# A change to a kernel

A Trainium2 kernel in Tile. Each change is traced through the code before it is run; then its result is given, and at the end why.

## The inputs

From the reference program:

~~~python
D_MODEL = 1024
BATCH = 1
SEQ = 2048
DEPTH = 1
N_MIXERS = 3
EPS = 1e-6
CONV_WIDTH = 3
E_CONV = 2 * D_MODEL
HEAD_DIM = 64
ATT_HEADS = D_MODEL // HEAD_DIM
E_ATT = ATT_HEADS * HEAD_DIM
DILATION_PATTERNS = ((128, 1), (512, 4), (2048, 16))
N_DIL_GROUPS = len(DILATION_PATTERNS)
ATT_BLOCK = 128
REL_BUCKETS = 32
REL_MAX_DIST = 2048
NEG_INF = -1e30
E_SSM = D_MODEL
SSM_GROUP = 16
SSM_GROUPS = E_SSM // SSM_GROUP
SSM_STATE = 64
DT_MIN = 0.001
DT_MAX = 0.1
kernel_name = 'hybrid_conv_dilattn_s5_adaln_trunk'
_drawn_inputs = setup_inputs
def setup_inputs(seed: int = 0) -> dict:
    key = jax.random.key(seed)
    ks = iter(jax.random.split(key, 64))
    def nrm(shape, scale):
        return jax.random.normal(next(ks), shape, jnp.float32) * scale
    D = D_MODEL
    inp = {}
    inp['x'] = nrm((BATCH, SEQ, D), 1.0)
    inp['c'] = nrm((BATCH, D), 1.0)
    inp['rel_bias'] = nrm((REL_BUCKETS, N_DIL_GROUPS * ATT_HEADS), 0.1)
    inp['final_g'] = 1.0 + nrm((D,), 0.01)
    def ada(prefix):
        inp[prefix + 'ada_w'] = nrm((D, 3 * D), 0.5 * D ** -0.5)
        inp[prefix + 'ada_b'] = nrm((3 * D,), 0.01)
    def conv_layer(prefix):
        ada(prefix)
        inp[prefix + 'w_in'] = nrm((D, 4 * E_CONV), D ** -0.5)
        inp[prefix + 'conv_w'] = nrm((CONV_WIDTH, E_CONV), CONV_WIDTH ** -0.5)
        inp[prefix + 'conv_b'] = nrm((E_CONV,), 0.01)
        inp[prefix + 'w_out'] = nrm((E_CONV, D), E_CONV ** -0.5)
    conv_layer('l0_')
    ada('l1_')
    inp['l1_w_in'] = nrm((D, (3 * N_DIL_GROUPS + 1) * E_ATT), D ** -0.5)
    inp['l1_w_out'] = nrm((E_ATT, D), E_ATT ** -0.5)
    ada('l2_')
    inp['l2_w_in'] = nrm((D, 2 * E_SSM), D ** -0.5)
    inp['l2_log_dt'] = jax.random.uniform(next(ks), (SSM_GROUPS,), jnp.float32, math.log(DT_MIN), math.log(DT_MAX))
    inp['l2_lambda_re'] = -0.5 + nrm((SSM_GROUPS, SSM_STATE), 0.01)
    inp['l2_lambda_im'] = math.pi * jnp.arange(SSM_STATE, dtype=jnp.float32)[None, :] + nrm((SSM_GROUPS, SSM_STATE), 0.01)
    inp['l2_b_re'] = nrm((SSM_GROUPS, SSM_STATE, SSM_GROUP), (2 * SSM_GROUP) ** -0.5)
    inp['l2_b_im'] = nrm((SSM_GROUPS, SSM_STATE, SSM_GROUP), (2 * SSM_GROUP) ** -0.5)
    inp['l2_c_re'] = nrm((SSM_GROUPS, SSM_GROUP, SSM_STATE), SSM_STATE ** -0.5)
    inp['l2_c_im'] = nrm((SSM_GROUPS, SSM_GROUP, SSM_STATE), SSM_STATE ** -0.5)
    inp['l2_d_skip'] = nrm((E_SSM,), 1.0)
    inp['l2_w_glu'] = nrm((E_SSM, E_SSM), E_SSM ** -0.5)
    inp['l2_b_glu'] = nrm((E_SSM,), 0.01)
    inp['l2_w_out'] = nrm((E_SSM, D), E_SSM ** -0.5)
    conv_layer('l3_')
    return inp
def setup_inputs(seed=0):
    import zlib
    import numpy as np
    out = dict(_drawn_inputs(seed))
    spreads = {}
    factors = {'final_g': 35.599, 'l0_ada_b': 5.339, 'l0_conv_b': 26.422}
    for name, (base, spread) in spreads.items():
        noise = np.random.default_rng([zlib.crc32(name.encode()), seed]).standard_normal(out[name].shape)
        drawn = base * np.exp(spread * noise) if base else spread * noise
        out[name] = jnp.asarray(drawn.astype(out[name].dtype))
    for name, factor in factors.items():
        out[name] = (out[name] * factor).astype(out[name].dtype)
    return out
~~~

## The kernel

This version passes the check below.

~~~python
from contextlib import ExitStack
import concourse.bass as bass
import concourse.tile as tile
from concourse import mybir
from concourse.masks import make_identity
from concourse._compat import with_exitstack
F32 = mybir.dt.float32
F32R = mybir.dt.float32r
AF = mybir.ActivationFunctionType
ALU = mybir.AluOpType
P = 128
EPS = 1e-6
@with_exitstack
def trunk_kernel(ctx: ExitStack, tc: tile.TileContext, x, c, final_g, ada_w, ada_b,
                 w_in, conv_w, conv_b, w_out, out):
    nc = tc.nc
    S, D = x.shape
    E = w_out.shape[0]
    CW = conv_w.shape[0]
    KD = D // P
    KH = KD // 2
    NJ = E // P
    CH = 512
    NH = 2
    SH = S // NH
    ST = CH // P
    NG = 2 * NJ
    U, GC, GB, Z = range(4)
    const = ctx.enter_context(tc.tile_pool(name="const", bufs=1))
    opp = ctx.enter_context(tc.tile_pool(name="opp", bufs=33))
    wp = ctx.enter_context(tc.tile_pool(name="wp", bufs=6))
    rawp = ctx.enter_context(tc.tile_pool(name="rawp", bufs=4))
    sp = ctx.enter_context(tc.tile_pool(name="sp", bufs=4))
    elp = ctx.enter_context(tc.tile_pool(name="elp", bufs=12))
    small = ctx.enter_context(tc.tile_pool(name="small", bufs=8))
    psum = ctx.enter_context(tc.tile_pool(name="psum", bufs=8, space=bass.MemoryType.PSUM))
    dram = ctx.enter_context(tc.tile_pool(name="dram", bufs=1, space=bass.MemoryType.DRAM))
    def bank():
        return psum.tile([P, 512], F32, name="ps", tag="ps")
    def raw(name="raw"):
        return rawp.tile([P, D], F32, name=name, tag="raw")
    def el(name):
        return elp.tile([P, CH + CW - 1], F32, name=name, tag="el")
    def op(name, dt=F32R):
        return opp.tile([P, 2, CH], dt, name=name, tag="op")
    c_sb = const.tile([P, KD], F32, name="c_sb")
    nc.sync.dma_start(c_sb, c.rearrange("b (p r) -> (b p) r", p=P))
    sc = const.tile([P, KD], F32, name="sc")
    nc.scalar.activation(sc, c_sb, AF.Silu)
    ident = const.tile([P, P], F32, name="ident")
    make_identity(nc, ident)
    ones = const.tile([P, P], F32, name="ones")
    nc.vector.memset(ones, 1.0)
    ones_r = const.tile([P, P], F32R, name="ones_r")
    nc.vector.tensor_copy(ones_r, ones)
    nhalf = const.tile([P, 1], F32, name="nhalf")
    nc.vector.memset(nhalf, -0.5)
    tails = const.tile([P, NJ, CW - 1], F32, name="tails")
    nc.vector.memset(tails, 0.0)
    scale1 = const.tile([P, KD], F32, name="scale1")
    shift = const.tile([P, KD], F32, name="shift")
    cpar = const.tile([P, NJ, CW + 1], F32, name="cpar")
    y_d = dram.tile([NJ, P, S], F32, name="y_d")
    h_d = dram.tile([2, KD, P, CH], F32, name="h_d")
    gate_d = dram.tile([2, P, 512], F32, name="gate_d")
    op_d = [None] + [dram.tile([7, KH, P, 2, CH], F32, name=f"op_d{i}") for i in range(1, 4)]
    acc_d = dram.tile([S // P, P, D], F32, name="acc_d")
    def warm_up(ps, a, n):
        for _ in range(n):
            nc.tensor.matmul(ps[:, :a.shape[1]], lhsT=a[:, :P], rhs=a, start=True, stop=True)
    def in_order(mark):
        last = {}
        for i in nc.cur_bb.bb.instructions[mark:]:
            if i.engine in last:
                tc.add_manual_dep(i, last[i.engine].name, mybir.DependencyInfo(
                    mybir.DependencyClass.NoSync, mybir.DependencyReason.DATA), reason="in_order")
            last[i.engine] = i
    def square_sum(src, scratch):
        ss = small.tile([P, 1], F32, name="ss", tag="ss")
        nc.scalar.activation(scratch, src, AF.Square, scale=float(D) ** -0.5, accum_out=ss)
        return ss
    def rstd(ss):
        ms = small.tile([P, 1], F32, name="ms", tag="ms")
        nc.gpsimd.tensor_scalar_add(ms, ss, EPS)
        rs = small.tile([P, 1], F32, name="rs", tag="rs")
        nc.gpsimd.tensor_tensor(rs, ms, nhalf, ALU.pow)
        return rs
    def load_x(ci):
        xs = []
        for t in range(ci * ST, (ci + 1) * ST):
            a = op("xn", F32)
            nc.sync.dma_start(a.rearrange("p h n -> p (h n)"), x[t * P:(t + 1) * P, :])
            xs.append(a)
        return xs
    def rstds(xs):
        return [rstd(square_sum(a, op("sq", F32))) for a in xs]
    def scale_x(xs, rss, on_act=False):
        for a, rs in zip(xs, rss):
            if on_act:
                nc.scalar.mul(a, a, rs)
            else:
                nc.vector.tensor_scalar_mul(a, a, rs)
    def turn_x(xns, k):
        tp = bank()
        for t in range(ST):
            turn_one(tp, xns, k, t)
        return tp
    def turn_one(tp, xns, k, t):
        nc.tensor.transpose(tp[:, t * P:(t + 1) * P], xns[t][:, k // KH, k % KH * P:(k % KH + 1) * P], ident)
    def make_h(a, tp, k):
        nc.scalar.activation(a, tp, AF.Identity, bias=shift[:, k:k + 1], scale=scale1[:, k:k + 1])
    def split(src, hi, lo, eng):
        nc.scalar.copy(hi, src)
        eng.tensor_sub(lo, src, hi.bitcast(F32))
    def split_op(src, eng=nc.vector):
        t = op("b")
        split(src, t[:, 0], t[:, 1], eng)
        return t
    ada_v = ada_w.rearrange("(p r) (t n) -> p r t n", p=P, t=3)
    MC = 2 * P
    AR = 2
    def mod_start(k):
        m = sp.tile([P, 2, MC], F32, name="mod", tag="sp")
        nc.gpsimd.memset(m, 0.0)
        nc.gpsimd.dma_start(m[0:1], ada_b.rearrange("(o t n) -> o t n", o=1, t=3)[:, 0:2, k * P:k * P + MC])
        return m
    def load_ada(k):
        tiles = []
        for r in range(0, KD, AR):
            a = op("ada", F32).rearrange("p r (t n) -> p r t n", t=2)
            for t in range(2):
                nc.sync.dma_start(a[:, :, t, :], ada_v[:, r:r + AR, t, k * P:k * P + MC])
            tiles.append(a)
        return tiles
    def mod_sum(m, tiles, lo, hi):
        for i, a in list(enumerate(tiles))[lo:hi]:
            for r in range(AR):
                nc.vector.scalar_tensor_tensor(m, a[:, r], sc[:, i * AR + r:i * AR + r + 1], m, ALU.mult, ALU.add)
    def mod_turn(m, tiles, k):
        ps = bank()
        cols = slice(k % 2 * P, (k % 2 + 1) * P)
        for t in range(2):
            todo = [(a[:, r, t, cols], sc[:, (KD // AR - len(tiles) + i) * AR + r:][:, :1])
                    for i, a in enumerate(tiles) for r in range(AR)] + [(m[:, t, cols], ones[:, 0:1])]
            for n, (a, b) in enumerate(todo):
                nc.tensor.matmul(ps[:, t:t + 1], lhsT=a, rhs=b, start=n == 0, stop=n == len(todo) - 1)
                if n % 2 and (t, n) != (1, len(todo) - 1):
                    yield
        nc.scalar.copy(shift[:, k:k + 1], ps[:, 0:1])
        nc.scalar.add(scale1[:, k:k + 1], ps[:, 1:2], 1.0)
        yield
    def make_gate():
        m = op("gate_m", F32).rearrange("p h n -> p (h n)")
        nc.vector.memset(m, 0.0)
        nc.sync.dma_start(m[0:1], ada_b.rearrange("(o t n) -> o t n", o=1, t=3)[:, 2, :])
        loaded = []
        for r in range(KD + 1):
            if r < KD:
                a = op("ada_g", F32).rearrange("p h n -> p (h n)")
                nc.sync.dma_start(a, ada_v[:, r, 2, :])
                loaded.append((a, r))
                yield
            if r > 0:
                a, i = loaded.pop(0)
                nc.vector.scalar_tensor_tensor(m, a, sc[:, i:i + 1], m, ALU.mult, ALU.add)
                yield
        parts = [op("m_part").rearrange("p h n -> p (h n)") for _ in range(2)]
        split(m, *parts, nc.vector)
        yield
        yield
        for h in range(2):
            ps = bank()
            for n, a in enumerate(parts):
                nc.tensor.matmul(ps, lhsT=ones_r, rhs=a[:, h * 512:(h + 1) * 512], start=n == 0, stop=n == 1)
            g = el("gate")[:, :512]
            nc.scalar.copy(g, ps)
            nc.sync.dma_start(gate_d[h], g)
            yield
    def load_conv():
        rs = []
        for h in range(E // D):
            r = op("conv", F32).rearrange("p h n -> p (h n)")
            cols = slice(h * D, (h + 1) * D)
            nc.gpsimd.dma_start(r[0:CW, :], conv_w[:, cols])
            nc.gpsimd.dma_start(r[CW:CW + 1, :], conv_b[cols].unsqueeze(0))
            rs.append(r)
        return rs
    def turn_conv(rs):
        ps = bank()
        for j in range(NJ):
            i = j % KD
            nc.tensor.transpose(ps[:, j * (CW + 1):(j + 1) * (CW + 1)], rs[j // KD][:CW + 1, i * P:(i + 1) * P],
                                ident[:CW + 1, :CW + 1])
        nc.vector.tensor_copy(cpar.rearrange("p j w -> p (j w)"), ps[:, :NJ * (CW + 1)])
    w_view = w_in.rearrange("(k p) (q j n) -> p k q j n", p=P, q=4, j=NJ)
    OPERAND = {1: "A11", 2: "A12", 3: "S4", 4: "A22", 5: "S1", 6: "S2", 7: "S3"}
    def rows(g):
        return [(q, g // 2) for q in ((GC, GB) if g % 2 else (Z, U))]
    class Weights:
        def __init__(self, hf, g):
            self.a = []
            for i in range(2):
                r = raw()
                if hf < NH:
                    q, j = rows(g)[i]
                    src = w_view[:, :, q, j, :]
                else:
                    src = y_d[(hf - NH) * KD:(hf - NH + 1) * KD, :, (2 * g + i) * P:(2 * g + i + 1) * P]
                    src = src.rearrange("j p n -> p j n")
                nc.sync.dma_start(r.rearrange("p (k n) -> p k n", k=KD), src)
                self.a.append([r[:, h * CH:(h + 1) * CH] for h in range(2)])
            self.s = {}
        def sum(self, name):
            if name[0] == "A":
                return self.a[int(name[1]) - 1][int(name[2]) - 1]
            if name in self.s:
                return self.s[name]
            (a11, a12), (a21, a22) = self.a
            if name == "S1":
                d = sp.tile([P, CH], F32, name="s1", tag="sp")
                nc.vector.tensor_add(d, a21, a22)
            elif name == "S2":
                s1 = self.sum("S1")
                d = sp.tile([P, CH], F32, name="s2", tag="sp")
                nc.vector.tensor_sub(d, s1, a11)
            elif name == "S3":
                d = a21
                nc.vector.tensor_sub(d, a11, a21)
            else:
                d = self.sum("S2")
                nc.vector.tensor_sub(d, a12, d)
            self.s[name] = d
            return d
        def operand(self, p):
            t = wp.tile([P, 2, CH], F32R, name="w", tag="w")
            split(self.sum(OPERAND[p]), t[:, 0], t[:, 1], nc.vector)
            return t
    PASSES = ((1, 0), (0, 0), (0, 1))
    EARLY = ((0, 0), (1, 0), (0, 1))
    def product(ps, w, b, first, last):
        for k in range(KH):
            for n, (i, m) in enumerate(PASSES):
                nc.tensor.matmul(ps, lhsT=w[:, i, k * P:(k + 1) * P], rhs=b[k][:, m],
                                 start=first and k == 0 and n == 0, stop=k == KH - 1 and n == 2,
                                 skip_group_check=True)
    class Mixer:
        def __init__(self, hf, j):
            self.hf, self.j = hf, j
            self.sz, self.v, self.gc, self.gb = {}, {}, {}, {}
        def finish(self):
            j = self.j
            for ci in range(2):
                v = self.v[ci]
                left = tails[:, j, :] if ci == 0 else self.v[0][:, CH:CH + 2]
                nc.gpsimd.tensor_copy(v[:, 0:2], left)
                t = el("t")[:, :CH]
                nc.scalar.activation(t, v[:, 2:], AF.Identity, bias=cpar[:, j, 3:4], scale=cpar[:, j, 2:3])
                for w in (1, 0):
                    nc.vector.scalar_tensor_tensor(t, v[:, w:CH + w], cpar[:, j, w:w + 1], t, ALU.mult, ALU.add)
                nc.gpsimd.tensor_mul(t, t, self.sz[ci])
                nc.vector.tensor_mul(t, t, self.gb[ci])
                r0 = self.hf * SH + ci * CH
                nc.sync.dma_start(y_d[j, :, r0:r0 + CH], t)
                yield
            nc.gpsimd.tensor_copy(tails[:, j, :], self.v[1][:, CH:CH + 2])
    mixers = {}
    def mixer(hf, g):
        if (hf, g // 2) not in mixers:
            mixers[hf, g // 2] = Mixer(hf, g // 2)
        return mixers[hf, g // 2]
    class Pair:
        def __init__(self, hf, g):
            self.g, self.mx = g, mixer(hf, g)
            self.ps, self.c22 = {}, None
        def target(self, p):
            name = {1: "A", 2: "A", 6: "B", 7: "D", 4: "D", 5: "C", 3: "C"}[p]
            first = name not in self.ps
            if first:
                self.ps[name] = bank()
            return self.ps[name], first
        def run(self, p, w, bops):
            ps, first = self.target(p)
            product(ps, w, bops[p], first, True)
            self.take(p, ps)
        def keep_p1(self, a, eng=None):
            self.u = a
            (eng or nc.scalar.copy)(a, self.ps["A"])
        def take_c11(self, a=None):
            mx, ps = self.mx, self.ps["A"]
            if self.g % 2 == 0:
                mx.sz[0] = el("sz")[:, :CH] if a is None else a
                nc.scalar.activation(mx.sz[0], ps, AF.Silu)
            elif a is not None:
                mx.gc[0] = a
                nc.scalar.copy(a, ps)
            else:
                nc.vector.tensor_mul(mx.v[0][:, 2:], ps, mx.v[0][:, 2:])
        def take(self, p, ps):
            mx, b = self.mx, self.g % 2
            if p == 1:
                self.keep_p1(el("u")[:, :CH])
            elif p == 6:
                nc.vector.tensor_add(self.u, ps, self.u)
            elif p in (7, 5) and self.c22 is None:
                t = el("gb" if b else "v")
                if b:
                    self.c22 = mx.gb[1] = t[:, :CH]
                else:
                    mx.v[1] = t
                    self.c22 = t[:, 2:]
                nc.vector.tensor_add(self.c22, ps, self.u)
            elif p in (7, 5):
                nc.vector.tensor_add(self.c22, ps, self.c22)
            elif p == 2:
                self.take_c11()
            elif p == 4:
                t = el("gb" if b else "v")
                if b:
                    c21 = mx.gb[0] = t[:, :CH]
                else:
                    mx.v[0] = t
                    c21 = t[:, 2:]
                nc.vector.tensor_add(c21, ps, self.u)
            else:
                nc.vector.tensor_add(self.u, ps, self.u)
                if b == 0:
                    mx.sz[1] = self.u
                    nc.scalar.activation(self.u, self.u, AF.Silu)
                else:
                    if 0 in mx.gc:
                        nc.vector.tensor_mul(mx.v[0][:, 2:], mx.gc[0], mx.v[0][:, 2:])
                    nc.vector.tensor_mul(mx.v[1][:, 2:], self.u, mx.v[1][:, 2:])
    class OutPair(Pair):
        def __init__(self, hf, g):
            self.ps = {}
            self.ts = (2 * g, 2 * g + 1)
            self.last = hf == NH + 1
            self.xa = []
            for t in self.ts:
                a = op("xa", F32)
                src = acc_d[t] if self.last else x[t * P:(t + 1) * P, :]
                nc.sync.dma_start(a.rearrange("p h n -> p (h n)"), src)
                self.xa.append(a)
        def add(self, i, h, b):
            a = self.xa[i][:, h]
            nc.vector.tensor_add(a, b, a)
        def take(self, p, ps):
            if p == 1:
                self.u = el("u")[:, :CH]
                nc.scalar.copy(self.u, ps)
            elif p == 6:
                nc.vector.tensor_add(self.u, ps, self.u)
            elif p == 7:
                self.add(1, 1, ps)
                self.add(1, 1, self.u)
            elif p == 5:
                self.add(1, 1, ps)
            elif p == 2:
                self.add(0, 0, ps)
            elif p == 4:
                self.add(1, 0, ps)
                self.add(1, 0, self.u)
                self.finish(1)
            else:
                self.add(0, 1, self.u)
                self.add(0, 1, ps)
                self.finish(0)
        def finish(self, i):
            a, t = self.xa[i], self.ts[i]
            if not self.last:
                nc.sync.dma_start(acc_d[t], a.rearrange("p h n -> p (h n)"))
                return
            parts = []
            for h in range(2):
                ss = small.tile([P, 1], F32, name="ss", tag="ss")
                nc.scalar.activation(el("sq")[:, :CH], a[:, h], AF.Square, scale=float(D) ** -0.5, accum_out=ss)
                parts.append(ss)
            nc.gpsimd.tensor_add(parts[0], parts[0], parts[1])
            rs = rstd(parts[0])
            for h in range(2):
                nc.vector.scalar_tensor_tensor(a[:, h], a[:, h], rs, fg[0][:, h], ALU.mult, ALU.mult)
                nc.sync.dma_start(out[t * P:(t + 1) * P, h * CH:(h + 1) * CH], a[:, h])
    fg = []
    ORDER = (1, 6, 7, 5, 2, 4, 3)
    EU = 3
    early = [Pair(0, g) for g in list(range(0, 2 * EU, 2)) + list(range(1, 2 * EU, 2))]
    for pr in early:
        pr.target(1)
    def load_early(k):
        r = raw()[:, :2 * EU * P]
        for i, q in enumerate((Z, GC)):
            nc.sync.dma_start(r[:, i * EU * P:(i + 1) * EU * P].rearrange("p (j n) -> p j n", j=EU),
                              w_view[:, k, q, 0:EU, :])
        return r
    def split_early(k):
        hi, lo = [wp.tile([P, 2 * EU * P], F32R, name="we", tag="w") for _ in range(2)]
        split(we.pop(k), hi, lo, nc.vector)
        wk[k] = hi, lo
    def half_block():
        ts = [op("hr", F32) for _ in range(2)]
        return [ts[k // 2][:, k % 2] for k in range(KH)]
    keep = {}
    def kept(e, name):
        if early[e].g < 2 or name == "c11" and early[e].g % 2 == 0:
            return el("keep")[:, :CH]
        if not keep.get("n", 0) % 2:
            keep["t"] = op("keep", F32)
        keep["n"] = keep.get("n", 0) + 1
        return keep["t"][:, 1 - keep["n"] % 2]
    h0, h1, t2 = [], [], []
    bops = {1: [], 2: [], 3: [], 4: [], 5: [], 6: [], 7: []}
    ada, we, wk, mods = {}, {}, {}, {}
    ON_DVE = {0: 3, 6: 2}
    def sum_mod(k, half=None):
        n = ON_DVE.get(k, KD // AR)
        lo, hi = {None: (0, n), 0: (0, n // 2), 1: (n // 2, n)}[half]
        mod_sum(mods[k], ada[k], lo, hi)
    def turn_mod(k):
        k2 = k // 2 * 2
        yield from mod_turn(mods[k2], ada[k2][ON_DVE.get(k2, KD // AR):], k)
    def turn_h0(k, new=()):
        tp = bank()
        for t in range(ST):
            turn_one(tp, x0, k, t)
            if t == 0 and k > 0:
                split_early(k)
            if t < ST - 1:
                yield
        for j in new:
            yield
            yield from turn_mod(j)
        if k % KH == 0:
            h0.extend(half_block())
        make_h(h0[k], tp, k)
        bops[1 if k < KH else 2].append(split_op(h0[k]))
        yield
    def turn_h1(k):
        tp = bank()
        for t in range(ST):
            turn_one(tp, x1, k, t)
            if t < ST - 1:
                yield
        if k % KH == 0:
            h1.extend(half_block())
        make_h(h1[k], tp, k)
        make_t(k)
        split_t(k - 1)
        yield
    def make_t(k):
        if k < KH:
            nc.vector.tensor_sub(h0[k], h1[k], h0[k])
        else:
            t2.append(el("t2")[:, :CH])
            nc.vector.tensor_sub(t2[-1], h1[k], h0[k - KH])
    def split_t(k):
        if 0 <= k < KH:
            bops[5].append(split_op(h0[k]))
        elif k >= KH:
            bops[6].append(split_op(t2[k - KH]))
    def run_all(job):
        for _ in job:
            pass
    work = [(0, g + d, p) for g in range(0, 2 * EU, 2) for p in (6, 5, 7, 4, 3) for d in range(2)]
    work += [(0, g, p) for g in range(2 * EU, NG) for p in ORDER]
    work += [(1, g, p) for g in range(NG) for p in ORDER]
    work += [(hf, g, p) for hf in (2, 3) for g in range(S // P // 2) for p in ORDER]
    sequence = list(dict.fromkeys((hf, g) for hf, g, _ in sorted(work, key=lambda w: w[:2])))
    pairs = {(0, pr.g): pr for pr in early}
    weights, ready = {}, {}
    AHEAD = 4
    def load_weights(i):
        if i < len(sequence) and sequence[i] not in weights:
            weights[sequence[i]] = Weights(*sequence[i])
    def prepare(n):
        if n >= len(work):
            return
        hf, g, p = work[n]
        i = sequence.index((hf, g))
        for d in (0, 1):
            load_weights(i + d)
        ready[n] = weights[hf, g].operand(p)
    def now(f, *args):
        f(*args)
        return
        yield
    def pause(n):
        for _ in range(n):
            yield
    mark = len(nc.cur_bb.bb.instructions)
    warm_up(early[-1].ps["A"], ones, 36)
    x0 = load_x(0)
    for k in range(0, KD, 2):
        mods[k] = mod_start(k)
    ada[0] = load_ada(0)
    we[0] = load_early(0)
    we[1] = load_early(1)
    ada[2] = load_ada(2)
    we[2] = load_early(2)
    we[3] = load_early(3)
    scale_x(x0, rstds(x0), True)
    conv = load_conv()
    first = turn_h0(0)
    for _ in range(ST - 1):
        next(first)
        warm_up(early[-1].ps["A"], ones, 3)
    sum_mod(0)
    split_early(0)
    run_all(turn_mod(0))
    run_all(first)
    run_all(turn_mod(1))
    rs1 = []
    JOBS = {
        0: lambda: [now(sum_mod, 2, 0), turn_h0(1), now(sum_mod, 2, 1)],
        1: lambda: [turn_h0(2, (2,)), turn_mod(3), now(turn_conv, conv), now(sum_mod, 4, 0)],
        2: lambda: [turn_h0(3), now(sum_mod, 4, 1), now(lambda: rs1.extend(rstds(x1[:2])))],
        3: lambda: [turn_h0(4, (4,)), turn_mod(5), now(lambda: scale_x(x1[:2], rs1[:2]))],
        4: lambda: [turn_h0(5), now(sum_mod, 6), now(lambda: rs1.extend(rstds(x1[2:]))),
                    now(lambda: scale_x(x1[2:], rs1[2:]))],
        5: lambda: [turn_h0(6, (6,)), turn_h1(0), turn_mod(7), turn_h1(1)],
        6: lambda: [turn_h0(7), turn_h1(2), turn_h1(3), turn_h1(4)],
        7: lambda: [turn_h1(5), turn_h1(6), now(prepare, 0), turn_h1(7), now(prepare, 1)],
    }
    for k in range(KD):
        if k == 0:
            ada[4] = load_ada(4)
            x1 = load_x(1)
            we[4] = load_early(4)
        elif k == 1:
            we[5] = load_early(5)
            ada[6] = load_ada(6)
        elif k == 2:
            we[6] = load_early(6)
            we[7] = load_early(7)
        elif k == 3:
            load_weights(0)
        elif k == 5:
            load_weights(1)
        jobs = JOBS[k]()
        b = bops[1 if k < KH else 2][k % KH]
        slots = [(n, e) for n in range(len(EARLY)) for e in range(2 * EU)]
        if k in (KH - 1, KH):
            slots.sort(key=lambda s: s[1])
        for n, e in slots:
            i, m = EARLY[n]
            nc.tensor.matmul(early[e].ps["A"], lhsT=wk[k][i][:, e * P:(e + 1) * P], rhs=b[:, m],
                             start=k == 0 and n == 0, stop=k % KH == KH - 1 and n == 2, skip_group_check=True)
            if k == KH - 1 and n == 2:
                early[e].keep_p1(kept(e, "p1"))
            while jobs and next(jobs[0], StopIteration) is StopIteration:
                jobs.pop(0)
        for j in jobs:
            run_all(j)
    split_t(KD - 1)
    for e, pr in enumerate(early):
        pr.take_c11(kept(e, "c11"))
    in_order(mark)
    def make_t3():
        for k in range(KH):
            nc.vector.tensor_sub(h1[k], h1[KH + k], h1[k])
            bops[7].append(split_op(h1[k]))
    def make_t4():
        for k in range(KH):
            nc.vector.tensor_sub(h0[KH + k], h0[KH + k], t2[k])
            bops[4].append(split_op(h0[KH + k]))
    def make_b22():
        for k in range(KH):
            bops[3].append(split_op(h1[KH + k]))
    def make_second():
        for ci in range(2):
            xs = load_x(2 + ci)
            yield
            yield
            for a in xs:
                scale_x([a], rstds([a]))
                yield
            yield
            for k in range(KD):
                a = el("h2")[:, :CH]
                make_h(a, turn_x(xs, k), k)
                nc.sync.dma_start(h_d[ci, k], a)
                yield
        for k in range(KH):
            (b11, b21), (b12, b22) = ab = [op("hr", F32).rearrange("p h n -> h p n") for _ in range(2)]
            for ci in range(2):
                for i in range(2):
                    nc.sync.dma_start(ab[ci][i], h_d[ci, k + i * KH])
            yield
            yield
            yield from put_operands(1, k, b11, b21, b12, b22)
    def put_operands(hf, k, b11, b21, b12, b22):
        def put(p, src):
            t = split_op(src)
            nc.sync.dma_start(op_d[hf][p - 1, k], t.bitcast(F32))
        put(1, b11)
        yield
        put(2, b21)
        yield
        put(3, b22)
        yield
        t2 = el("t2")[:, :CH]
        nc.vector.tensor_sub(b11, b12, b11)
        put(5, b11)
        yield
        nc.vector.tensor_sub(t2, b22, b11)
        put(6, t2)
        yield
        nc.vector.tensor_sub(b12, b22, b12)
        put(7, b12)
        yield
        nc.vector.tensor_sub(b21, b21, t2)
        put(4, b21)
        yield
    def make_wo():
        gate = op("gate", F32)
        nc.sync.dma_start(gate, gate_d.rearrange("h p n -> p h n"))
        for hf in (2, 3):
            for k in range(KH):
                ab = [op("wr", F32) for _ in range(2)]
                for i, a in enumerate(ab):
                    j = (hf - NH) * KD + i * KH + k
                    nc.sync.dma_start(a.rearrange("p h n -> p (h n)"), w_out[j * P:(j + 1) * P, :])
                yield
                yield
                for a in ab:
                    nc.vector.tensor_mul(a, a, gate)
                    yield
                (b11, b12), (b21, b22) = [(a[:, 0], a[:, 1]) for a in ab]
                yield from put_operands(hf, k, b11, b21, b12, b22)
    def side():
        yield from make_second()
        yield from make_gate()
    jobs = []
    for n in range(2, AHEAD):
        prepare(n)
    make_t3()
    ops = [bops, {}, {}, {}]
    last = {hf: g for hf, g in sequence}
    for n, (hf, g, p) in enumerate(work):
        prepare(n + AHEAD)
        if n == 1:
            make_t4()
        if n == 3:
            make_b22()
        if (hf, g) not in pairs:
            pairs[hf, g] = Pair(hf, g) if hf < NH else OutPair(hf, g)
        pr = pairs[hf, g]
        if (hf, g, p) == (3, 0, 1):
            fg.append(op("fg", F32))
            nc.sync.dma_start(fg[0].rearrange("p h n -> p (h n)"), final_g.partition_broadcast(P))
        pr.run(p, ready.pop(n), ops[hf])
        if (hf, g, p) == (0, 2 * EU, 1):
            jobs.append(side())
        elif (hf, g, p) == (1, 0, 1):
            jobs.append(make_wo())
        if hf < 3 and g == last[hf]:
            ops[hf + 1][p] = []
            for k in range(KH):
                t = op("b")
                nc.sync.dma_start(t.bitcast(F32), op_d[hf + 1][p - 1, k])
                ops[hf + 1][p].append(t)
        if p == ORDER[-1]:
            del pairs[hf, g]
            weights.pop((hf, g), None)
            if hf < NH and g % 2:
                jobs.insert(0, pr.mx.finish())
                del mixers[hf, g // 2]
        if n % 2 == 0 or len(jobs) > 1:
            while jobs:
                if next(jobs[0], StopIteration) is StopIteration:
                    jobs.pop(0)
                    continue
                break
    for j in jobs:
        for _ in j:
            pass
_INS = ['x', 'c', 'final_g', 'l0_ada_w', 'l0_ada_b', 'l0_w_in', 'l0_conv_w', 'l0_conv_b', 'l0_w_out']
def build(shapes):
    import concourse.bacc as _bacc
    nc = _bacc.Bacc("TRN2", target_bir_lowering=False, num_devices=1)
    args = [nc.dram_tensor(f"in_{n}_dram", shapes[n], F32, kind="ExternalInput").ap() for n in _INS]
    args[0] = args[0].rearrange("b s d -> (b s) d")
    o = nc.dram_tensor("out_0_dram", shapes['x'], F32, kind="ExternalOutput").ap()
    with tile.TileContext(nc) as tc:
        trunk_kernel(tc, *args, o.rearrange("b s d -> (b s) d"))
    return nc
def kernel(**inputs):
    import numpy as _np
    from concourse.bass_utils import run_bass_kernel_spmd as _run
    arrays = {n: _np.ascontiguousarray(inputs[n]) for n in _INS}
    nc = build({n: a.shape for n, a in arrays.items()})
    r = _run(nc, [{f"in_{n}_dram": a for n, a in arrays.items()}], core_ids=[0])
    return r.results[0]["out_0_dram"]
~~~

## The check

Each version is built for the chip and then run in the instruction-level simulator with its race detector on. The run must end, and the outputs must be finite and agree with the reference within bounds. A version can fail by a data race, a semaphore race, a deadlock, NaN or inf, wrong values, a read of memory that it has not written, or a refusal by the build. The simulator fills memory that was never written with NaN and refuses most reads of bytes that still belong to an earlier tile. Tile gives a tile its slot at its first write; tiles of one tag take their slots in the order in which the code first writes them, while other ready work may be reordered; a deadlock over slots is found when the kernel is built.

## Change 1, to the kernel above

~~~diff
--- before.py
+++ after.py
@@ -271,7 +271,7 @@
     class Pair:
         def __init__(self, hf, g):
             self.g, self.mx = g, mixer(hf, g)
-            self.ps, self.c22 = {}, None
+            self.ps, self.c22, self.spare = {}, None, None
         def target(self, p):
             name = {1: "A", 2: "A", 6: "B", 7: "D", 4: "D", 5: "C", 3: "C"}[p]
             first = name not in self.ps
@@ -298,7 +298,7 @@
         def take(self, p, ps):
             mx, b = self.mx, self.g % 2
             if p == 1:
-                self.keep_p1(el("u")[:, :CH])
+                self.keep_p1(self.spare() if self.spare else el("u")[:, :CH])
             elif p == 6:
                 nc.vector.tensor_add(self.u, ps, self.u)
             elif p in (7, 5) and self.c22 is None:
@@ -312,7 +312,7 @@
             elif p in (7, 5):
                 nc.vector.tensor_add(self.c22, ps, self.c22)
             elif p == 2:
-                self.take_c11()
+                self.take_c11(self.spare() if self.spare else None)
             elif p == 4:
                 t = el("gb" if b else "v")
                 if b:
@@ -403,6 +403,8 @@
     def kept(e, name):
         if early[e].g < 2 or name == "c11" and early[e].g % 2 == 0:
             return el("keep")[:, :CH]
+        return half_op()
+    def half_op():
         if not keep.get("n", 0) % 2:
             keep["t"] = op("keep", F32)
         keep["n"] = keep.get("n", 0) + 1
@@ -460,12 +462,17 @@
     def run_all(job):
         for _ in job:
             pass
-    work = [(0, g + d, p) for g in range(0, 2 * EU, 2) for p in (6, 5, 7, 4, 3) for d in range(2)]
-    work += [(0, g, p) for g in range(2 * EU, NG) for p in ORDER]
+    FILL = (2 * EU, 2 * EU + 1)
+    work = [(0, g, p) for g in FILL for p in (1, 2)]
+    work += [(0, g + d, p) for g in range(0, 2 * EU, 2) for p in (6, 5, 7, 4, 3) for d in range(2)]
+    work += [(0, g, p) for g in range(2 * EU, NG) for p in ORDER if g not in FILL or p > 2]
     work += [(1, g, p) for g in range(NG) for p in ORDER]
     work += [(hf, g, p) for hf in (2, 3) for g in range(S // P // 2) for p in ORDER]
     sequence = list(dict.fromkeys((hf, g) for hf, g, _ in sorted(work, key=lambda w: w[:2])))
     pairs = {(0, pr.g): pr for pr in early}
+    for g in FILL:
+        pairs[0, g] = Pair(0, g)
+        pairs[0, g].spare = half_op
     weights, ready = {}, {}
     AHEAD = 4
     def load_weights(i):
@@ -476,9 +483,11 @@
             return
         hf, g, p = work[n]
         i = sequence.index((hf, g))
-        for d in (0, 1):
+        for d in (0, 1) if n >= 2 * len(FILL) else (0,):
             load_weights(i + d)
         ready[n] = weights[hf, g].operand(p)
+        if n < 2 * len(FILL) and p == 2:
+            del weights[hf, g]
     def now(f, *args):
         f(*args)
         return
@@ -517,8 +526,9 @@
         4: lambda: [turn_h0(5), now(sum_mod, 6), now(lambda: rs1.extend(rstds(x1[2:]))),
                     now(lambda: scale_x(x1[2:], rs1[2:]))],
         5: lambda: [turn_h0(6, (6,)), turn_h1(0), turn_mod(7), turn_h1(1)],
-        6: lambda: [turn_h0(7), turn_h1(2), turn_h1(3), turn_h1(4)],
-        7: lambda: [turn_h1(5), turn_h1(6), now(prepare, 0), turn_h1(7), now(prepare, 1)],
+        6: lambda: [turn_h0(7), turn_h1(2), turn_h1(3), now(prepare, 0), now(prepare, 1),
+                    now(load_weights, 0), turn_h1(4)],
+        7: lambda: [turn_h1(5), now(prepare, 2), now(prepare, 3), now(load_weights, 1), turn_h1(6), turn_h1(7)],
     }
     for k in range(KD):
         if k == 0:
@@ -532,9 +542,9 @@
             we[6] = load_early(6)
             we[7] = load_early(7)
         elif k == 3:
-            load_weights(0)
+            load_weights(FILL[0])
         elif k == 5:
-            load_weights(1)
+            load_weights(FILL[1])
         jobs = JOBS[k]()
         b = bops[1 if k < KH else 2][k % KH]
         slots = [(n, e) for n in range(len(EARLY)) for e in range(2 * EU)]
@@ -630,16 +640,15 @@
         yield from make_second()
         yield from make_gate()
     jobs = []
-    for n in range(2, AHEAD):
-        prepare(n)
-    make_t3()
     ops = [bops, {}, {}, {}]
     last = {hf: g for hf, g in sequence}
     for n, (hf, g, p) in enumerate(work):
         prepare(n + AHEAD)
-        if n == 1:
+        if n == 2:
+            make_t3()
+        if n == 5:
             make_t4()
-        if n == 3:
+        if n == 7:
             make_b22()
         if (hf, g) not in pairs:
             pairs[hf, g] = Pair(hf, g) if hf < NH else OutPair(hf, g)
@@ -648,7 +657,7 @@
             fg.append(op("fg", F32))
             nc.sync.dma_start(fg[0].rearrange("p h n -> p (h n)"), final_g.partition_broadcast(P))
         pr.run(p, ready.pop(n), ops[hf])
-        if (hf, g, p) == (0, 2 * EU, 1):
+        if (hf, g, p) == (0, 2 * EU, ORDER[1]):
             jobs.append(side())
         elif (hf, g, p) == (1, 0, 1):
             jobs.append(make_wo())
~~~

### Trace

1. Hunks, in the diff's order.
 - `Pair.__init__` gains `self.spare = None`.
 - `take` for p 1 and p 2 takes its destination from `self.spare()` when it is set. The tag becomes `op` instead of `el`.
 - `kept` is split; `half_op` hands out half of an `op` tile per call.
 - `work` gains `FILL = (6, 7)` with passes 1 and 2 in front, and pairs (0,6) and (0,7) are built early with `spare = half_op`.
 - `prepare` loads only one weight set for n < 4, and deletes it after p 2.
 - JOBS 6 and 7 hold `prepare(0..3)` and `load_weights(0)`, `load_weights(1)`.
 - At k 3 and k 5 the loads are now for 6 and 7.
 - `make_t3`, `make_t4`, `make_b22` move to n = 2, 5, 7; `prepare(2)`, `prepare(3)` leave the post-loop.
 - `side()` starts at (0, 6, 6).

2. Weights. Does index 6 mean pair (0,6)? `sequence` is sorted by (hf, g), so index 6 is (0,6). `prepare(0)` and `prepare(1)` take `A11` and `A12`, which change no raw tile. `del weights[hf, g]` then lets (0,6) load again when `prepare` reaches (0,5), since d = 1 names the next entry. Tag `raw` has 4 slots: sets 6 and 7 use at most 4, both tiles of set 6 are free once `prepare(1)` is done, in time for set 0, and both of set 7 once `prepare(3)` is, in time for set 1. `self.s` of a new object is empty, so nothing stale is reused.

3. Tag `w`, 6 slots. At k = 6, `turn_h0(7)` runs `split_early(7)`, so wk[6] and wk[7] hold 4, and `prepare(0)`, `prepare(1)` make 6. `prepare(2)` and `prepare(3)` come in k = 7's jobs, after all of k = 6's matmuls are written, so wk[6]'s two slots come free. `prepare(4)` and `prepare(5)` take wk[7]'s slots after the loop. No cycle appears.

4. PSUM. Six early "A" banks stay live through the loop, with two for turns. The FILL pairs write their "A" banks at n = 0 and n = 2, after `pr.take_c11(...)` has read the early ones. Pass 2 finds "A" in `self.ps`, so `first` is False and the sum continues on P1, as in other pairs. `keep_p1` reads between the groups under tracked dependencies. This closes.

5. Operands present? FILL needs only bops[1] and bops[2], complete after k = 7. n = 4, 5 use bops[6]; n = 6, 7 use bops[5]; n = 8 needs bops[7] (made at n = 2); n = 10 needs bops[4] (made at n = 5); n = 12 needs bops[3] (made at n = 7). Each is traced before its first read.

6. Tag `op`, `bufs=33`. Do two more live tiles fit? First, the keep tiles. Early order is g = 0, 2, 4, 1, 3, 5. P1 halves in `op`: g = 2, 4, 3, 5. C11 halves in `op`: g = 3, 5. That is 6 halves, 3 tiles, and `keep["n"]` is 6, even. So FILL's first call opens a fourth tile (g = 6, `u` and `sz[0]`), and g = 7 opens a fifth (`u` and `gc[0]`).

7. Live `op` tiles after the loop: bops 1, 2, 5, 6 are 16. The upper h0 half-blocks are 2, and h1 is 4. The lower h0 blocks are free after `split_t(3)` and the last `make_t`. The keeps are 3. Total 25. x0, x1, ada and conv are finished.
 - n = 0: fourth keep tile, 26.
 - n = 2: `make_t3` adds 4 and frees the 2 lower h1 tiles: 28. Then (7,1) takes the fifth keep tile: 29.
 - n = 5: `make_t4` adds 4 and frees 2 upper h0 tiles: 31, with a peak of 32.
 - n = 7: `make_b22`. k = 0 makes 32; k = 1 makes 33, after which the block of h1[4], h1[5] is free: 32; k = 2 makes 33; k = 3 asks for a 34th.

8. Check of that count at b22's k = 3 by listing: bops 1, 2, 5, 6, 7, 4 are 24; bops[3] has 3; h1[6]/h1[7] share one tile; early keeps 3; FILL keeps 2. 24 + 3 + 1 + 3 + 2 = 33. The old order stood at 31 here, so the last split made 32 and fitted. As a check on the pool's design, the old `side` phase has 28 bops + 4 x tiles + 1 `sq` = 33, exactly the pool.

9. Can any of the 33 be released without bops[3][3]?
 - bops 1, 2, 4, 5, 6, 7 are read by all pairs up to g = 31, whose later passes and order come behind p 3 of early pairs; in any case pair g = 8 onward needs banks, `el` tiles and mixers whose chain includes p 3. Even if PE work were reordered, the last reader of each is pair 31, whose predecessors' buffers need p 3.
 - bops[3][0..2] are read by p 3 itself: `product` runs `for k in range(KH)`, so every p 3 group contains the k = 3 tile.
 - The h1[6]/h1[7] tile is read by `split_op(h1[KH + k])` at k = 3, the very instruction that wants the slot.
 - Early keep tiles 1 and 2 hold `self.u` of g = 2, 4, 3, 5, last read at or after p 3 (`nc.vector.tensor_add(self.u, ps, self.u)`). Tile 3 holds `mx.gc[0]`, read in the p 3 branch, `tensor_mul(mx.v[0][:, 2:], mx.gc[0], ...)`.
 - FILL tiles hold `u`, `sz[0]` and `gc[0]`; they are read at pairs 6 and 7's p 3 or in `finish`.
 So every release waits on p 3 or on the very split that wants the slot, p 3 waits on bops[3][3], and that tile waits for a release. Reordering of other ready work does not help, since first writes within the tag keep code order.

10. Later place: `side()` starts while the two FILL tiles are live: 28 + 2 + 4 x tiles would be 34. Pairs 6 and 7 and their `finish` need no new `op` tile, so that wait could resolve. It is not the first failure.

11. Forecast. Weights, `w` slots, PSUM banks and operand order close. The fault is the slot cycle on tag `op` at the fourth tile of `make_b22`: 33 held, one more wanted, none releasable before it. It does not depend on schedule and would be found when the kernel is built, as a deadlock over slots.

Verdict before the run: it deadlocks (chance of passing: 5 in 100).

### Result

The version deadlocked.

~~~text
DeadlockException: Deadlock detected!
Tile b_1004 (needed by I-1005, InstTensorCopy from kernel.py::113) is waiting for a slot of tag 'op' of pool 'opp' (bufs=33); all of that tag's slots are held by b_1001, b_280, b_333, b_390, b_452, b_518, b_560, b_634, b_674, b_691, b_705, b_719, b_746, b_763, b_788, b_803, b_812, b_876, b_880, b_884, b_888, b_945, b_949, b_953, b_957, b_995, b_998, hr_742, keep_513, keep_540, keep_823, keep_846, keep_904.
Tile raw_1478 (needed by I-1479, InstDMACopy from kernel.py::210) is waiting for a slot of tag 'raw' (without tag= or offset=, a tile's tag is its name) of pool 'rawp' (bufs=4); all of that tag's slots are held by raw_1085, raw_1270, raw_1293, raw_1295.
Tile w_1379 (needed by I-1381, InstTensorCopy from kernel.py::113) is waiting for a slot of tag 'w' (without tag= or offset=, a tile's tag is its name) of pool 'wp' (bufs=6); all of that tag's slots are held by w_1022, w_1040, w_1213, w_1231, w_1250, w_1353.
Tile ps_1445 (needed by I-1446, InstMatmult from kernel.py::243) is waiting for a slot of tag 'ps' (without tag= or offset=, a tile's tag is its name) of pool 'psum' (bufs=8); all of that tag's slots are held by ps_1007, ps_1190, ps_1216, ps_1235, ps_1254, ps_1400, ps_1426, ps_977.
If the tiles on a line above must be live at the same time, raise bufs= for their tag or give some of them another tag.
  line 699, in kernel: nc = build({n: a.shape for n, a in arrays.items()})
  line 692, in build: with tile.TileContext(nc) as tc:
~~~

## Trying a fix

Steps 8 and 9 found it: `b_1004` is `bops[3][3]`, the 34th claim on tag `op`. Of the 33 holders, `hr_742` is `h1[6]`/`h1[7]`, kept only for this split. Copying `h1[7]` to an `el` tile first frees it; FILL's early passes remain.

~~~diff
--- before.py
+++ after.py
@@ -575,5 +575,9 @@
     def make_b22():
         for k in range(KH):
-            bops[3].append(split_op(h1[KH + k]))
+            src = h1[KH + k]
+            if k == KH - 1:
+                src = el("b22")[:, :CH]
+                nc.vector.tensor_copy(src, h1[KH + k])
+            bops[3].append(split_op(src))
     def make_second():
         for ci in range(2):
~~~

After the k = 2 split and the copy, the half-block is free, so the last split makes 33. Tag `el` holds 6 keeps, at most 4 `t2` and one `v`, so the copy is the twelfth. Later `side()` wants 28 + 2 + 4 = 34 tiles, but pairs 6 and 7 and their `finish` need no `op` tile, so that wait should resolve. The remaining risk is a later fault that this deadlock hid. Chance of passing: 85 in 100.

The patched version passed the check.

The pass confirms that the patched version builds without a slot deadlock and that its values stay within bounds; it was not run on a chip. It also shows that the later wait at `side()` resolves, as the forecast expected. The patch cures the fault. It costs one VectorE copy and a short-lived `el` tile, and takes back no line of the change. The FILL halves in `half_op` may be another place to mend.

## Why change 1 failed

A slot comes free only after its tile's last use, and first writes within a tag keep code order. A cycle therefore forms when every holder's last use needs the requested tile, or is the very instruction that asks for it. The order of first writes is in the check's statement; the message names the wait and its holders. Before the change no FILL tile sat in `op`: 31 were held after the third split of `make_b22`, and the last made 32. The waits on `raw`, `w` and `ps` are likely downstream.

On a chip. The build stops while the instructions are being ordered, so no program exists and nothing reaches a chip.

The trace in hindsight. The trace's forecast was right. Steps 7 to 9 decided it: the message lists 27 `b` tiles, one `hr` and five `keep`, the trace's 33. The later wait of step 10, 28 + 2 + 4 = 34 when `side()` starts, was not reached in the first run. The patched version keeps both FILL tiles in `op`, so that wait can still arise there, and its pass shows that it resolves, as step 10 said it could.

To carry over. When a change keeps tiles live longer in a tag that other tiles share, add up the tag's live tiles at each later first write. Where the sum passes `bufs`, ask whether at least one holder can reach its last use without the tile being requested; if none can, the build deadlocks.
